# A change to a kernel

A Trainium2 kernel in raw Bass. Each change is traced through the code before it is run; then its result is given, and at the end why.

## The inputs

From the reference program:

~~~python
D_MODEL = 1024
BATCH = 1
SEQ = 512
DEPTH = 1
DEC_BATCH = 8
DEC_SEQ = 16
PAST_LEN = 1024
CHUNK = 64
GM_CHUNK = 128
GM_HEADS = 8
GM_HEAD_DIM = 128
GM_WIDTH = GM_HEADS * GM_HEAD_DIM
SSD_HEADS = 16
SSD_HEAD_DIM = 64
SSD_WIDTH = SSD_HEADS * SSD_HEAD_DIM
SSD_GROUPS = 2
SSD_STATE = 128
CONV_W = 4
CONV_DIM = SSD_WIDTH + 2 * SSD_GROUPS * SSD_STATE
D_MIX = GM_WIDTH + SSD_WIDTH
D_IN_PROJ = 2 * GM_WIDTH + SSD_WIDTH + CONV_DIM + SSD_HEADS
D_FF = 2816
N_MOD = 9
EPS = 1e-6
kernel_name = "hymba_gmlp_ssd_macaron_adaln_stream"
_drawn_inputs = setup_inputs
def setup_inputs(seed: int = 0) -> dict:
    key = jax.random.key(seed)
    ks = jax.random.split(key, 25)
    f32 = jnp.float32
    def nrm(k, shape, s):
        return jax.random.normal(k, shape, f32) * s
    dt0 = jnp.exp(jax.random.uniform(ks[17], (DEPTH, SSD_HEADS), f32, math.log(1e-3), math.log(1e-1)))
    return {
        "x_prompt": nrm(ks[0], (BATCH, SEQ, D_MODEL), 1.0),
        "x_sample": nrm(ks[1], (DEC_BATCH, DEC_SEQ, D_MODEL), 1.0),
        "state_ssm": nrm(ks[2], (DEPTH, DEC_BATCH, SSD_HEADS, SSD_HEAD_DIM, SSD_STATE), 0.1),
        "state_conv": nrm(ks[3], (DEPTH, DEC_BATCH, CONV_W - 1, CONV_DIM), 0.5),
        "c_prompt": nrm(ks[4], (BATCH, D_MODEL), 1.0),
        "c_sample": nrm(ks[5], (DEC_BATCH, D_MODEL), 1.0),
        "w_ada": nrm(ks[6], (DEPTH, D_MODEL, N_MOD * D_MODEL), 0.5 * D_MODEL ** -0.5),
        "b_ada": nrm(ks[7], (DEPTH, N_MOD * D_MODEL), 0.02),
        "norm_g": 1.0 + nrm(ks[8], (DEPTH, 3, D_MODEL), 0.02),
        "ffn_w1": nrm(ks[9], (DEPTH, 2, D_MODEL, 2 * D_FF), D_MODEL ** -0.5),
        "ffn_w2": nrm(ks[10], (DEPTH, 2, D_FF, D_MODEL), D_FF ** -0.5),
        "w_in": nrm(ks[11], (DEPTH, D_MODEL, D_IN_PROJ), D_MODEL ** -0.5),
        "gm_norm_g": 1.0 + nrm(ks[12], (DEPTH, GM_WIDTH), 0.02),
        "gm_ws": nrm(ks[13], (DEPTH, GM_HEADS, GM_CHUNK, GM_CHUNK), GM_CHUNK ** -0.5),
        "gm_b": 1.0 + nrm(ks[14], (DEPTH, GM_HEADS, GM_CHUNK), 0.02),
        "conv_w": nrm(ks[15], (DEPTH, CONV_W, CONV_DIM), CONV_W ** -0.5),
        "conv_b": nrm(ks[16], (DEPTH, CONV_DIM), 0.02),
        "dt_bias": dt0 + jnp.log(-jnp.expm1(-dt0)),
        "a_log": jnp.log(jax.random.uniform(ks[18], (DEPTH, SSD_HEADS), f32, 1.0, 16.0)),
        "d_skip": 1.0 + nrm(ks[19], (DEPTH, SSD_HEADS), 0.1),
        "ssd_norm_g": 1.0 + nrm(ks[20], (DEPTH, SSD_WIDTH), 0.02),
        "w_out": nrm(ks[21], (DEPTH, D_MIX, D_MODEL), D_MIX ** -0.5),
        "final_norm_g": 1.0 + nrm(ks[22], (D_MODEL,), 0.02),
        "w_ada_final": nrm(ks[23], (D_MODEL, 2 * D_MODEL), 0.5 * D_MODEL ** -0.5),
        "b_ada_final": nrm(ks[24], (2 * D_MODEL,), 0.02),
    }
def setup_inputs(seed=0):
    import zlib
    import numpy as np
    out = dict(_drawn_inputs(seed))
    spreads = {}
    factors = {'gm_norm_g': 8.398,
     'gm_b': 46.035,
     'd_skip': 5.295,
     'ssd_norm_g': 32.939,
     'final_norm_g': 2.875,
     'b_ada_final': 2.833}
    for name, (base, spread) in spreads.items():
        noise = np.random.default_rng([zlib.crc32(name.encode()), seed]).standard_normal(out[name].shape)
        drawn = base * np.exp(spread * noise) if base else spread * noise
        out[name] = __import__('jax').numpy.asarray(drawn.astype(out[name].dtype))
    for name, factor in factors.items():
        out[name] = (out[name] * factor).astype(out[name].dtype)
    return out
~~~

## The kernel

This version passes the check below. Parts that the changes do not touch are left out, as marked.

~~~python
import math
from contextlib import ExitStack, contextmanager
import concourse.bass as bass
from concourse import mybir
F32 = mybir.dt.float32
F32R = mybir.dt.float32r
ACT = mybir.ActivationFunctionType
ALU = mybir.AluOpType
AX = mybir.AxisListType
P = 128
D_MODEL = 1024
SEQ = 512
DEC_BATCH = 8
DEC_SEQ = 16
TOK = SEQ + DEC_BATCH * DEC_SEQ
HALF = TOK // 2
BANK = 512
TT = TOK // P
ST = TT - 1
KD = D_MODEL // P
NSTR = 1 + DEC_BATCH
GRP = TOK // DEC_SEQ
D_FF = 2816
# ... lines 24 to 46 left out
TAIL = NSTR * (CONV_W - 1)
R_NORM, R_FINAL, R_SSDN, R_CW, R_CB = 0, 24, 32, 40, 40 + CONV_W * CT
N_PAR = R_CB + CT
H0_RING = 4
# ... lines 51 to 56 stand in the diff
CH_DOWN = (CH_PAIR[0] + PARTS[0], CH_PAIR[1] + PARTS[1])
CH_LAST = ADA_MAIN - CH_PAIR[2]
def trunk_program(nc, x_prompt, x_sample, state_ssm, state_conv, c_prompt, c_sample, w_ada, b_ada, norm_g,
                  ffn_w1, ffn_w2, w_in, gm_norm_g, gm_ws, gm_b, conv_w, conv_b, dt_bias, a_log, d_skip,
                  ssd_norm_g, w_out, final_norm_g, w_ada_final, b_ada_final,
                  y_prompt, y_sample, ssm_prompt, conv_prompt, ssm_sample, conv_sample, gm_v_sample):
    top = ExitStack()
    def sb(name, shape, dt=F32, stack=None):
        return (stack or top).enter_context(nc.sbuf_tensor(name, shape, dt))
    def ps(name, cols):
        return top.enter_context(nc.psum_tensor(name, [P, cols], F32))
    def sem(name):
        return top.enter_context(nc.semaphore(name))
    xT = sb("xT", [P, KD * TOK])
    hn_hi = sb("hn_hi", [P, KD * TOK], F32R)
    hn_lo = sb("hn_lo", [P, KD * TOK], F32R)
# ... lines 73 to 79 left out
    ones_mean = sb("ones_mean", [P, P])
    ones = sb("ones", [P, P])
    upto = sb("upto", [P, 2, P])
    after = sb("after", [P, 2, P])
    stream_of = sb("stream_of", [P, DEC_BATCH])
    rT = sb("rT", [P, TOK])
    ssum = sb("ssum", [P, TOK])
    sq = sb("sq", [P, TOK])
    tmp = [sb(f"tmp{i}", [P, TOK]) for i in range(2)]
    tms = [sb(f"tms{i}", [P, P]) for i in range(2)]
    xadd = sb("xadd", [P, TOK])
# ... lines 91 to 96 stand in the diff
    ada_raw = [sb(f"ada_raw{i}", [P, KD * ADA_COLS], stack=reg) for i in range(ADA_RING)]
    ada_hi = [sb(f"ada_hi{i}", [P, KD * ADA_COLS], F32R, reg) for i in range(2)]
    ada_lo = [sb(f"ada_lo{i}", [P, KD * ADA_COLS], F32R, reg) for i in range(2)]
    ada_row = [sb(f"ada_row{i}", [2 * NSTR, ADA_COLS], stack=reg) for i in range(2)]
    c_row = sb("c_row", [NSTR, D_MODEL], stack=reg)
    c_sil = sb("c_sil", [NSTR, D_MODEL], stack=reg)
# ... lines 103 to 157 left out
    y_row = sb("y_row", [P, TT, D_MODEL], stack=reg)
    y_fm = [sb(f"y_fm{i}", [P, TOK], stack=reg) for i in range(2)]
    reg.close()
    acc = [ps("acc0", 2 * BANK), ps("acc1", 2 * BANK)]
    pB = ps("pB", 2 * BANK)
# ... lines 163 to 168 left out
    c_silu = sem("c_silu")
    c_tr, c_used, c_split = sem("c_tr"), sem("c_used"), sem("c_split")
    par_tr, par_done = sem("par_tr"), sem("par_done")
# ... lines 172 to 177 stand in the diff
    w_in_sb = [sem(f"w_in_sb{i}") for i in range(2)]
    whi_done, wlo_done = sem("whi_done"), sem("wlo_done")
    unit_done = sem("unit_done")
    acc_free = [sem(f"acc_free{i}") for i in range(2)]
    sq_ready, sq_added = sem("sq_ready"), sem("sq_added")
    x_ready = sem("x_ready")
    rms_mm, rms_sqrt, rinv_ready = sem("rms_mm"), sem("rms_sqrt"), sem("rinv_ready")
# ... lines 185 to 214 left out
    of_ready, of_tr, of_done, y_out = sem("of_ready"), sem("of_tr"), sem("of_done"), sem("y_out")
    def halves(t):
        return t[:, :].rearrange("p (h x) -> p h x", h=2)[:, :, 0:HALF]
    def split2(ap):
        return ap.rearrange("p (h x) -> p h x", h=2)
    def tile(t, f):
        return t[:, bass.ds(f * TOK, TOK)]
    def kxn(w, k, n):
        return w[:, 0:k * n].rearrange("p (k n) -> p k n", n=n)
# ... lines 224 to 230 left out
    ch_rows = [pC[0:2 * NSTR, i * BANK:i * BANK + ADA_COLS] for i in range(2)]
# ... lines 232 to 238 left out
    w1 = ffn_w1[0].rearrange("a (k p) n -> a p k n", p=P)
# ... lines 240 to 249 left out
    U_F0 = 0
    U_DT = ffn_units
    U_X = U_DT + 1
# ... lines 253 to 255 left out
    U_OY = U_OG + KD
    U_F1 = U_OY + KD
# ... lines 258 to 274 left out
    class Steps:
        def __init__(self, eng, s):
            self.eng, self.s, self.n, self.i, self.start, self.per = eng, s, 0, None, 0, 0
        def done(self, ins):
            ins.then_inc(self.s, 1)
            self.n += 1
            v = self.n if self.i is None else self.i * self.per + (self.n - self.start * self.per)
            self.eng.wait_ge(self.s, v)
    def repeat(eng, steps, per, start, stop, body):
        if stop - start == 1:
            body(start)
            return
        with eng.Fori(start, stop) as i:
            n0 = steps.n if steps else 0
            if steps:
                steps.i, steps.start, steps.per = i, start, per
            body(i)
            if steps:
                assert steps.n - n0 == per, (steps.n - n0, per)
                steps.n = n0 + per * (stop - start)
                steps.i = None
# ... lines 296 to 304 stand in the diff
        eng.wait_ge(acc_free[p], (n + 1 - p) // 2)
    def wait(eng, s, v):
        if not isinstance(v, int) or v > 0:
            eng.wait_ge(s, v)
    block = top.enter_context(nc.Block())
    @block.sync
    def _(sp):
        def first_col(col):
            return col if isinstance(col, int) else sp.snap(col)
        def load_unit(n, i, rows, col):
            col = first_col(col)
            wait(sp, wlo_done, n - 1 + i * 2)
            k = unit_tiles(n, i)
# ... lines 318 to 324 stand in the diff
                n, h0 = part_unit(u0, part), PART0[part]
# ... lines 326 to 332 stand in the diff
                if u0 == U_F0:
                    have = CH_LAST if part == 2 else kh
                    if part == 0:
                        pair(0, chunk=CH_PAIR[0])
                    repeat(sp, None, 0, int(part == 0), have, lambda i: pair(i, chunk=CH_PAIR[part]))
                elif part == 0:
                    have = kh
                    repeat(sp, None, 0, 0, kh, lambda i: pair(i, chunk=ADA_MAIN, src=wadaf, m0=ADA_MAIN))
# ... lines 341 to 354 left out
        def load_first(m):
            sp.dma_start(kxn(ada_raw[m % ADA_RING], KD, ADA_COLS),
                         wada[:, :, m * ADA_COLS:(m + 1) * ADA_COLS]).then_inc(ada_in[m % ADA_RING], 16)
        sp.dma_start(c_row[0:1, :], c_prompt).then_inc(setup_in, 16)
        sp.dma_start(c_row[1:NSTR, :], c_sample).then_inc(setup_in, 16)
        sp.dma_start(b_row[0:N_MOD * KD, :], b_ada[0].rearrange("(r c) -> r c", c=P)).then_inc(setup_in, 16)
        sp.dma_start(b_row[N_MOD * KD:MODT, :], b_ada_final.rearrange("(r c) -> r c", c=P)).then_inc(setup_in, 16)
        for r, src in ((R_NORM, norm_g[0].rearrange("a (r c) -> (a r) c", c=P)),
# ... lines 363 to 366 left out
            sp.dma_start(p_row[r:r + src.shape[0], :], src).then_inc(setup_in, 16)
        for q, src in enumerate((dt_bias, a_log, d_skip)):
            sp.dma_start(vecs[:, q, :], src[0].partition_broadcast(P)).then_inc(vecs_in, 16)
        for c in range(TT):
            src = x_prompt[0, c * P:(c + 1) * P, :] if c < ST else x_sample.rearrange("b t d -> (b t) d")
# ... lines 372 to 381 stand in the diff
        load_unit(U_DT, 0, win, COL_DT)
        sp.wait_ge(unit_done, U_DT)
        sp.dma_start(st_row[:, :], state_conv[0].rearrange("b k c -> (b k) c")).then_inc(st_in, 16)
        repeat(sp, None, 0, 0, CT // 2, load_two(U_X, win, COL_X))
        load_two(U_Z, win, COL_Z)(0)
        sp.wait_ge(tail_out, 32)
        for j in range(H0_RING):
            sp.dma_start(h0s[j][:, :, :], h0_d[j]).then_inc(h0_in[j], 16)
# ... lines 390 to 392 left out
        for j in range(H0_RING, HP):
            sp.wait_ge(h1_out[j % H0_RING], 16 * (j // H0_RING))
            sp.dma_start(h0s[j % H0_RING][:, :, :], h0_d[j]).then_inc(h0_in[j % H0_RING], 16)
        sp.wait_ge(ssd_over, 1)
        sp.dma_start(wst[:, :, :], ws_t).then_inc(ws_in, 16)
        sp.wait_ge(ws_zero, 1)
        for b in range(DEC_BATCH):
            r = slice(b * DEC_SEQ, (b + 1) * DEC_SEQ)
            sp.dma_start(wsb[r, :, r], ws_t[0:DEC_SEQ, :, 0:DEC_SEQ]).then_inc(ws_blk_in, 16)
        sp.dma_start(gm_g[:, :], gm_norm_g[0].partition_broadcast(P)).then_inc(gm_vec_in, 16)
        sp.dma_start(gm_bias[:, :], gm_b[0].rearrange("h t -> (h t)").partition_broadcast(P)).then_inc(gm_vec_in, 16)
        def vu(i):
            load_unit(U_V + 2, i, win, i * P + (COL_V + P))
            load_unit(U_V + 3, i, win, i * P + (COL_U + P))
        repeat(sp, None, 0, 0, KD - 1, vu)
# ... lines 408 to 413 stand in the diff
        def select(t, pattern, mult, base):
            st.done(nc.gpsimd.affine_select(out=t, in_=t, pattern=pattern, compare_op=ALU.is_ge, fill=0.0,
                                            base=base, channel_multiplier=mult))
        st.done(nc.gpsimd.memset(ident[:, :], 0.0))
# ... lines 418 to 423 stand in the diff
        nc.gpsimd.memset(after[:, :, :], 1.0)
        st.done(nc.gpsimd.memset(stream_of[:, :], 1.0))
# ... lines 426 to 433 left out
        nc.gpsimd.tensor_tensor(out=pairsum[:, :], in0=ident[0:2 * NSTR, 0:NSTR],
                                in1=ident[0:2 * NSTR, NSTR:2 * NSTR], op=ALU.add).then_inc(masks_done, 1)
# ... lines 436 to 452 left out
        pool.wait_ge(unit_done, U_DT)
# ... lines 454 to 466 left out
        def v_store(i):
            pool.wait_ge(vn_ready, i + 1)
            pool.dma_start(gm_v_sample[0].rearrange("b t d -> (b t) d")[:, bass.ds(i * P, P)],
                           xadd[:, ST * P:TT * P]).then_inc(v_out, 16)
        repeat(pool, None, 0, 0, KD, v_store)
# ... lines 472 to 484 stand in the diff
        def unit(n, i, hi, lo, k_ready, ks=None):
            p, kt = n % 2, unit_tiles(n, i)
            wh, wl = kxn(whi[p], kt, P), kxn(wlo[p], kt, P)
            ks = range(kt) if ks is None else ks
            if ks[0] == 0:
                pe.wait_ge(wlo_done, i * 2 + (n + 1))
                wait(pe, acc_free[p], i + n // 2)
            for k in ks:
                k_ready(k)
                for t, (w, a) in enumerate(((wh, hi), (wh, lo), (wl, hi))):
                    for h in range(2):
                        last = mm(acc[p][:, h * BANK:h * BANK + HALF], w[:, k, :],
                                  a[:, k * TOK + h * HALF:k * TOK + (h + 1) * HALF],
# ... lines 498 to 503 stand in the diff
            pe.wait_ge(sq_added, (m + 1) * KD)
            for h in range(2):
                last = mm(pC[:, h * BANK:h * BANK + HALF], ones_mean[:, :], ssum[:, h * HALF:(h + 1) * HALF],
                          start=True, stop=True)
            last.then_inc(rms_mm, 1)
        def to_tokens(out, src, used, v):
            wait(pe, used, v)
# ... lines 511 to 520 left out
        mm(pB[:, BANK + P:BANK + P + N_PAR], p_row[0:N_PAR, :], ident[0:N_PAR, 0:N_PAR],
           start=True, stop=True).then_inc(par_tr, 1)
        for c in range(TT):
            pe.wait_ge(x_in[c], 16)
            wait(pe, xt_done, c - 1)
            for f in range(KD):
                last = nc.tensor.transpose(acc[c % 2][:, f * P:(f + 1) * P], x_row[c][:, f * P:(f + 1) * P],
                                           ident[:, :])
# ... lines 529 to 535 stand in the diff
                              start=(k == 0 and t == 0), stop=(k == KD - 1 and t == 1))
            last.then_inc(ch_mm, 1)
        def chunk_cols(i, m, bank, row):
            pe.wait_ge(ch_row, i + (m + 1))
            for f in range(2):
# ... lines 541 to 550 stand in the diff
        def ffn(u0, m, t0):
            first_one = u0 == U_F0
# ... lines 553 to 562 stand in the diff
                have, chunk = chunks_of(u0, part)
                if have:
                    repeat_peeled(pe, have, lambda i: pair(i, chunk=chunk), n)
                if have < kh:
                    repeat(pe, None, 0, have, kh, pair)
# ... lines 568 to 570 left out
                def down(i, n=n + 2 * kh, part=part):
                    chunk = CH_DOWN[part] if first_one and part < 2 else None
                    unit(n, i, hid_hi, hid_lo, hid_wait)
                    if chunk is not None:
                        chunk_rows(i, chunk, 0, shi, slo)
                    unit(n + 1, i, hid_hi, hid_lo, hid_wait)
                    if chunk is not None:
# ... lines 578 to 587 stand in the diff
                      start=True, stop=True)
        last.then_inc(st_tr, 1)
        pe.wait_ge(st_done, 1)
        def conv_tr_tile(p, i, j, src=None):
            pe.wait_ge(xcv_ready, i * 2 + (j + 1))
            to_tokens(pB, tmp[p] if src is None else src, conv_tr_used, i * 2 + j).then_inc(conv_tr, 1)
        def x_pair(i):
# ... lines 595 to 602 stand in the diff
        evacuated(pe, U_DT)
        for c in range(TT):
            last = mm(pC[:, c * 32:(c + 1) * 32], sq[96:P, c * P:(c + 1) * P], ident[96:P, 96:P],
                      start=True, stop=True)
        last.then_inc(dt_tr, 1)
        repeat(pe, None, 0, 1, XT_ // 2, x_pair)
        for j in range(XT_, CT):
            unit(U_X + j, 0, hn_hi, hn_lo, lambda k: None)
# ... lines 611 to 642 left out
        def seg(s):
            pe.wait_ge(wd_ready, s + 2)
            wait(pe, gexp_done, s)
# ... lines 646 to 649 left out
        def within(s):
            pe.wait_ge(g_ready, s + 1)
            wait(pe, y_done, s)
# ... lines 653 to 657 left out
        for s in range(ST * SSD_G):
# ... lines 659 to 664 left out
            def inner(k, s=s, c=c, g=g):
                if k == KD // 2:
# ... lines 667 to 669 left out
                    else:
                        wait(pe, hst_ready, s)
# ... lines 672 to 674 left out
        pe.wait_ge(hst_ready, ST * SSD_G)
        pe.wait_ge(gexp_done, ST * SSD_G)
# ... lines 677 to 679 left out
        def state_tr(j):
            pe.wait_ge(h0_in[j % H0_RING], 16 * (j // H0_RING + 1))
            wait(pe, h0T_ready, j)
# ... lines 683 to 690 left out
        for j in range(HP):
            g, jj = divmod(j, HP // SSD_G)
            pe.wait_ge(bblk_ready, g + 1)
            wait(pe, h1_ready, j)
# ... lines 695 to 702 left out
            if jj == 0 and g:
                pe.wait_ge(y_done, ST * SSD_G + g)
# ... lines 705 to 712 left out
        def y_tile(k):
# ... lines 714 to 717 left out
            wait(pe, yz_ready, k - 1)
# ... lines 719 to 730 left out
        def mix(h):
            pe.wait_ge(vn_ready, h + 1)
            wait(pe, mix_used, h)
# ... lines 734 to 737 left out
        def vu(i):
# ... lines 739 to 742 left out
            to_tokens(pB, tmp[0], vc_ready, i).then_inc(vt_tr, 1)
# ... lines 744 to 751 left out
        to_tokens(pB, tmp[0], vc_ready, 0).then_inc(vt_tr, 1)
        vu(1)
        repeat(pe, None, 0, 2, KD, vu)
        for d in range(2):
            unit(U_OG + d, 0, gm_hi, gm_lo, lambda k: pe.wait_ge(gm_ready, KD - 1), ks=range(KD - 1))
# ... lines 757 to 766 left out
        def oy(i):
            for d in range(2):
                unit(U_OY + d, i, hn_hi, hn_lo, lambda k: pe.wait_ge(yfm_split, k + 1))
# ... lines 770 to 773 left out
        for f in range(KD):
# ... lines 775 to 777 left out
            to_tokens(acc[f % 2], y_fm[f % 2], of_done, f - 1).then_inc(of_tr, 1)
    @block.scalar
    def _(act):
        st = Steps(act, act_step)
        A = nc.scalar.activation
        def hi(n, i=0):
            if isinstance(i, int) and n + 2 * i >= U_END:
                return
            p, w = n % 2, unit_tiles(n, i) * P
            act.wait_ge(w_in_sb[p], i * 16 + 16 * (n // 2 + 1))
            wait(act, unit_done, i * 2 + (n - 1))
            A(whi[p][:, 0:w], wraw[p][:, 0:w], ACT.Copy).then_inc(whi_done, 1)
        def done(n, i=0):
            act.wait_ge(unit_done, i * 2 + (n + 1))
        def rms_root(m):
            act.wait_ge(rms_mm, m + 1)
            A(split2(rT[:, :]), halves(pC), ACT.Sqrt, bias=eps_t[:, 0:1]).then_inc(rms_sqrt, 1)
        def norm(m, hn0, shift, dst=None):
            for f in range(KD):
                b = modc[:, shift + f, 0:1]
                if dst is None:
# ... lines 799 to 801 left out
                    A(hn_hi[:, f * TOK + SEQ:(f + 1) * TOK], tms[f % 2][:, :], ACT.Copy).then_inc(nhi_ready, 1)
                else:
                    act.wait_ge(prod_ready, prod0[0] + f + 1)
                    wait(act, of_tr, f - 1)
                    A(dst[f % 2][:, 0:SEQ], tmp[f % 2][:, 0:SEQ], ACT.Identity, bias=b)
                    act.wait_ge(tms_ready, tms0[0] + f + 1)
                    A(dst[f % 2][:, SEQ:TOK], tms[f % 2][:, :], ACT.Copy).then_inc(of_ready, 1)
# ... lines 809 to 811 left out
        act.wait_ge(setup_in, 16 * 9)
        A(c_sil[:, :], c_row[:, :], ACT.Silu).then_inc(c_silu, 1)
# ... lines 814 to 820 stand in the diff
              acc[c % 2][:, :].rearrange("p (f t) -> p f t", t=P), ACT.Copy).then_inc(xt_done, 1)
        def chunk_hi(i, m, dst, src):
            A(dst[:, :], src[:, :], ACT.Copy).then_inc(ch_hi, 1)
        def chunk_row(i, m, bank, row):
            act.wait_ge(ch_mm, i + (m + 1))
            A(row[:, :], ch_rows[bank], ACT.Copy).then_inc(ch_row, 1)
        for c in range(TT):
# ... lines 828 to 841 stand in the diff
            act.wait_ge(s_in, i * 16 + 16 * (m - ADA_FIRST + 1))
            if not (isinstance(i, int) and m == ADA_FIRST):
                act.wait_ge(ch_mm, i + m)
            chunk_hi(i, m, shi, sraw)
        def stream_row(i, m):
            if not (isinstance(i, int) and m == ADA_FIRST):
                act.wait_ge(ch_tr, i + m)
            chunk_row(i, m, 0, srow)
        def ffn(u0, t0, squares):
            first_one = u0 == U_F0
            for part, kh in enumerate(PARTS):
                n = part_unit(u0, part)
                h0 = t0 + PART0[part]
# ... lines 855 to 861 stand in the diff
                    hi(n + 2, i)
                    if chunk is not None:
                        stream_row(i, chunk)
                    evacuated(act, n + 1, i)
                    A(tile(hid_hi, i), hidp[:, :], ACT.Copy).then_inc(hhi_ready, 1)
                have, chunk = chunks_of(u0, part)
# ... lines 868 to 873 left out
                def down(i, n=n, last=(part == 2), part=part):
# ... lines 875 to 877 left out
                    for d in range(2):
# ... lines 879 to 881 left out
                        if last:
                            act.wait_ge(x_ready, i * 2 + (x0[0] + d + 1))
                            act.wait_ge(sq_added, i * 2 + (squares + d))
                            A(sq[:, :], tile(xT, i * 2 + d), ACT.Square).then_inc(sq_ready, 1)
                repeat(act, None, 0, 0, KD // 2 - 1, down)
# ... lines 887 to 901 stand in the diff
        act.wait_ge(st_tr, 1)
        A(stT[:, :, :], pB[:, 0:CT * 24].rearrange("p (j r) -> p j r", r=24), ACT.Copy).then_inc(st_done, 1)
        def xbc(n, i, j, last=False):
            p = n % 2
            b = j % 2
            hi(n + 1, i)
            done(n, i)
            wait(act, conv_done, i * 2 + (j - 1))
            A(xpad[b][:, 3:3 + HALF], acc[p][:, 0:HALF], ACT.Copy)
            A(xpad[b][:, 3 + HALF:PAD_P], acc[p][:, BANK:BANK + SEQ - HALF], ACT.Copy)
            A(by_stream(xpad[b][:, PAD_P:PAD], PAD_S)[:, :, 3:PAD_S],
              by_stream(acc[p][:, BANK + SEQ - HALF:BANK + HALF]), ACT.Copy).then_inc(acc_free[p], 1)
            act.wait_ge(conv_done, i * 2 + (j + 1))
            if j < XT_:
                dst = tmp[b]
                wait(act, conv_tr, i * 2 + (j - 1))
# ... lines 918 to 922 left out
        def conv_out(i, j):
# ... lines 924 to 928 left out
            A(dst, pB[:, 0:TOK].rearrange("p (c n) -> p c n", c=TT), ACT.Copy).then_inc(conv_tr_used, 1)
# ... lines 930 to 944 left out
        A(dt_e[:, :], dt_e[:, :], ACT.Ln, bias=1.0).then_inc(dt_e_ready, 1)
        act.wait_ge(tail_tr, 1)
        A(tail_row[:, 0:2 * BANK], acc[1][0:TAIL, :], ACT.Copy)
        A(tail_row[:, 2 * BANK:CONV_DIM], pC[0:TAIL, 0:CONV_DIM - 2 * BANK], ACT.Copy).then_inc(tail_done, 1)
# ... lines 949 to 953 left out
        def decay(s):
            act.wait_ge(seg_done, s + 1)
            wait(act, y_mm, s)
            A(gd[:, :, :].rearrange("p a b -> p (a b)"), pB[:, :], ACT.Exp).then_inc(gexp_done, 1)
        def silu_z(j):
            n = U_Z + j
            done(n)
            A(split2(tile(zs, j)), halves(acc[n % 2]), ACT.Silu).then_inc(acc_free[n % 2], 1)
# ... lines 962 to 968 left out
        for q in range(2):
            A(hout[q], pB[:, q * BANK:(q + 1) * BANK], ACT.Copy).then_inc(hout_ready, 1)
        for j in range(HP):
            act.wait_ge(h0_tr, j + 1)
            wait(act, ys_mm, j)
            A(h0T[:, :, :].rearrange("p a b -> p (a b)"), acc_h0[:, :], ACT.Copy).then_inc(h0T_ready, 1)
            if j < SSD_G:
                decay(ST * SSD_G + j)
        def v_stats(h):
            act.wait_ge(vc_ready, h + 1)
            A(sq[:, :], tmp[1][:, :], ACT.Square).then_inc(vsq_ready, 1)
            act.wait_ge(vvar_ready, h + 1)
            A(stat[:, 3, :], stat[:, 2, :], ACT.Sqrt, bias=eps_t[:, 0:1], scale=1.0 / P).then_inc(vstd_ready, 1)
        def gm_hi_part(h):
            act.wait_ge(gmp_ready, h + 1)
            A(tile(gm_hi, h), gmp[:, :], ACT.Copy).then_inc(gmhi_ready, 1)
        def vu(i):
            first = not after_first(i)
            hi(U_V + 1, i)
            if first:
                for j in range(KD):
                    act.wait_ge(yz_ready, j + 1)
                    wait(act, sq_added, 2 * KD + j)
                    A(sq[:, :].rearrange("p (c n) -> p c n", c=TT), ytm3[:, :, j * P:(j + 1) * P], ACT.Square
                      ).then_inc(sq_ready, 1)
# ... lines 994 to 996 left out
            wait(act, vt_tr, i)
            A(split2(tmp[0][:, :]), halves(acc[U_V % 2]), ACT.Gelu_apprx_tanh).then_inc(acc_free[U_V % 2], 1)
# ... lines 999 to 1005 left out
            A(split2(gu[:, :]), halves(acc[(U_V + 1) % 2]), ACT.Gelu_apprx_tanh).then_inc(acc_free[(U_V + 1) % 2], 1)
# ... lines 1007 to 1015 left out
        for f in range(KD):
            act.wait_ge(yp_ready, f + 1)
            A(tile(hn_hi, f), tmp[f % 2][:, :], ACT.Copy).then_inc(yhi_ready, 1)
            if f + 2 < KD:
                hi(U_OG + f + 4)
        for f in range(KD):
            if f:
                hi(U_OY + f + 1)
            act.wait_ge(x_ready, x0[0] + f + 1)
# ... lines 1025 to 1030 stand in the diff
        rms_root(4)
        act.wait_ge(mod_ready, 3)
        norm(4, 0, 9 * KD, y_fm)
    @block.vector
    def _(dve):
        V = nc.vector
        st = Steps(dve, dve_step)
        def lo(n, i=0):
            if isinstance(i, int) and n + 2 * i >= U_END:
                return
            p, w = n % 2, unit_tiles(n, i) * P
            dve.wait_ge(whi_done, i * 2 + (n + 1))
            V.tensor_tensor(out=wlo[p][:, 0:w], in0=wraw[p][:, 0:w], in1=whi[p][:, 0:w].bitcast(F32),
                            op=ALU.subtract).then_inc(wlo_done, 1)
        def done(n, i=0):
            dve.wait_ge(unit_done, i * 2 + (n + 1))
        def add_gated(n, i, f, q, count_x):
# ... lines 1048 to 1056 left out
            else:
                st.done(ins)
        def add_square(k, fresh=False):
            dve.wait_ge(sq_ready, k + 1)
            V.tensor_tensor(out=ssum[:, :], in0=ssum[:, :], in1=sq[:, :], op=ALU.add).then_inc(sq_added, 1)
# ... lines 1062 to 1068 stand in the diff
                V.scalar_tensor_tensor(out=tmp[f % 2][:, 0:SEQ], in0=xT[:, f * TOK:f * TOK + SEQ],
                                       scalar=modc[:, scale + f, 0:1], in1=rT[:, 0:SEQ],
# ... lines 1071 to 1076 stand in the diff
                    prod(f + 1)
                if not to_hn and f:
                    result(f - 1)
                if not to_hn:
# ... lines 1081 to 1085 left out
                V.tensor_tensor(out=hn_lo[:, b:c], in0=tms[f % 2][:, :], in1=hn_hi[:, b:c].bitcast(F32),
                                op=ALU.subtract).then_inc(hn_ready, 1)
            nhi0[0] += KD
        nhi0 = [0]
        dve.wait_ge(c_used, 1)
        V.tensor_tensor(out=c_hl[:, :, NSTR:2 * NSTR], in0=pB[:, 0:KD * NSTR].rearrange("p (k c) -> p k c", c=NSTR),
                        in1=c_hl[:, :, 0:NSTR].bitcast(F32), op=ALU.subtract).then_inc(c_split, 1)
        dve.wait_ge(par_tr, 1)
        V.tensor_copy(b_col[:, :], pB[:, BANK:BANK + MODT])
# ... lines 1095 to 1101 stand in the diff
            dve.wait_ge(ch_tr, i + (m + 1))
            b = b_col[:, bass.ds(i * 2 + 2 * m, 2)].unsqueeze(2).broadcast_to([P, 2, NSTR])
            V.tensor_tensor(out=modc[:, bass.ds(i * 2 + 2 * m, 2), :],
# ... lines 1105 to 1114 stand in the diff
            g = par[:, row:row + KD].unsqueeze(2).broadcast_to([P, KD, NSTR])
            v = modc[:, scale:scale + KD, :]
            return V.scalar_tensor_tensor(out=v, in0=v, scalar=1.0, in1=g, op0=ALU.add, op1=ALU.mult)
# ... lines 1118 to 1125 left out
        dve.wait_ge(ch_sum, ADA_FIRST)
        norm_scale(R_NORM, KD).then_inc(mod_ready, 1)
        def ffn(u0, q, t0, sq0):
            first_one = u0 == U_F0
            for part, kh in enumerate(PARTS):
                n = part_unit(u0, part)
                h0 = t0 + PART0[part]
# ... lines 1133 to 1139 stand in the diff
                    wait(dve, hid_ready, i + h0)
                    V.tensor_tensor(out=split2(hidp[:, :]), in0=split2(silg[:, :]), in1=halves(acc[(n + 1) % 2]),
                                    op=ALU.mult).then_inc(acc_free[(n + 1) % 2], 1)
                    dve.wait_ge(hhi_ready, i + (h0 + 1))
                    V.tensor_tensor(out=tile(hid_lo, i), in0=hidp[:, :], in1=tile(hid_hi, i).bitcast(F32),
                                    op=ALU.subtract).then_inc(hid_ready, 1)
# ... lines 1146 to 1168 left out
                def down(i, n=n, last=last, part=part):
                    chunk = CH_DOWN[part] if first_one and part < 2 else None
                    if chunk is not None:
                        chunk_lo(i, chunk, slo, sraw, shi)
                    for d in range(2):
                        lo(n + d + 1, i)
                        add_gated(n + d, i, i * 2 + d, q, last)
                        if last:
                            add_square(i * 2 + (sq0 + d))
                    if chunk is not None:
# ... lines 1179 to 1192 stand in the diff
            lo(n + 1, i)
            V.tensor_copy(by_stream(xpad[b][:, PAD_P:PAD], PAD_S)[:, :, 0:3],
                          stT[:, bass.ds(i * 2 + j, 1), :].rearrange("p a (b k) -> p (a b) k", k=3))
# ... lines 1196 to 1198 left out
            st.done(V.tensor_copy(t[:, 3:TAIL].rearrange("p (b k) -> p b k", k=3),
                                  by_stream(xpad[b][:, PAD_P:PAD], PAD_S)[:, :, DEC_SEQ:PAD_S]))
            wait(dve, xcv_ready, i * 2 + j)
# ... lines 1202 to 1222 left out
        V.tensor_tensor(out=by_tile(dt_z), in0=pC[:, 0:TT * 32].rearrange("p (c h) -> p c h", h=32)[:, :, 16:32],
                        in1=per_head[0], op=ALU.add).then_inc(dt_z_ready, 1)
        st.done(V.tensor_scalar(out=vecs[:, 1, :], in0=vecs[:, 1, :], scalar1=-1.0, scalar2=None, op0=ALU.mult))
        dve.wait_ge(dt_e_ready, 1)
        st.done(V.scalar_tensor_tensor(out=dt_v[:, :], in0=dt_z[:, :], scalar=0.0, in1=dt_e[:, :],
                                       op0=ALU.max, op1=ALU.add))
        st.done(V.tensor_tensor(out=by_tile(dt_a), in0=by_tile(dt_v), in1=per_head[1], op=ALU.mult))
        heads = lambda ap: ap.rearrange("p (h x) -> p h x", x=HDIM)
        wide = lambda ap: ap.unsqueeze(2).broadcast_to([P, HG, HDIM])
        def parts(s):
            c, g = divmod(s, SSD_G)
            return c, g, c * HEADS + g * HG, ytm3[:, c, g * BANK:(g + 1) * BANK]
        def make_wd(s):
            c, g, h0, x = parts(s)
            wait(dve, seg_done, s)
# ... lines 1238 to 1240 left out
        def make_xdt(s):
            c, g, h0, x = parts(s)
            wait(dve, y_mm, s)
            st.done(V.tensor_tensor(out=heads(xdt), in0=heads(x), in1=wide(dt_v[:, h0:h0 + HG]), op=ALU.mult))
            V.tensor_tensor(out=heads(xds), in0=heads(xdt), in1=wide(expo[:, 1, h0:h0 + HG]), op=ALU.mult)
        def make_g(s):
            c, g, h0, x = parts(s)
# ... lines 1248 to 1250 left out
            wait(dve, y_done, s)
# ... lines 1252 to 1255 left out
        def add_before(s):
            c, g, h0, x = parts(s)
# ... lines 1258 to 1261 left out
        def add_within(s):
            c, g, h0, x = parts(s)
            dve.wait_ge(y_mm, s + 1)
            V.tensor_tensor(out=x, in0=yt2, in1=pC[:, 0:BANK], op=ALU.add).then_inc(y_done, 1)
# ... lines 1266 to 1277 left out
        for s in range(ST * SSD_G):
            c, g, h0, x = parts(s)
            wait(dve, st_mm, s)
# ... lines 1281 to 1294 left out
            if c:
                V.tensor_tensor(out=hs, in0=hs, in1=pC[:, BANK:2 * BANK], op=ALU.add).then_inc(hst_ready, 1)
            else:
                V.tensor_copy(hs, pC[:, BANK:2 * BANK]).then_inc(hst_ready, 1)
# ... lines 1299 to 1344 left out
        lo(U_V + 1)
        dve.wait_ge(hout_out, 32)
        st.done(V.memset(ssum[:, :], 0.0))
        for j in range(KD):
            dve.wait_ge(yt_tr, j + 1)
# ... lines 1350 to 1356 stand in the diff
        dve.wait_ge(ws_tr, 1)
        for kind, src in enumerate((pB, pC)):
# ... lines 1359 to 1363 left out
        def v_norm(h):
# ... lines 1365 to 1377 left out
            wait(dve, v_out, h * 16)
            wait(dve, mix_mm, h)
# ... lines 1380 to 1382 left out
        def gm_out(h):
            bias = gm_bias[:, bass.ds(h * P, P)]
# ... lines 1385 to 1407 left out
        lo(U_OG + 2)
        dve.wait_ge(v_out, 16 * KD)
        add_gated(U_OG, 0, 0, 1, False)
        lo(U_OG + 3)
        add_gated(U_OG + 1, 0, 1, 1, False)
# ... lines 1413 to 1418 stand in the diff
                                   ).then_inc(yp_ready, 1)
            dve.wait_ge(yhi_ready, f + 1)
            V.tensor_tensor(out=tile(hn_lo, f), in0=tmp[f % 2][:, :], in1=tile(hn_hi, f).bitcast(F32), op=ALU.subtract
                            ).then_inc(yfm_split, 1)
            if f + 2 < KD:
                lo(U_OG + f + 4)
                add_gated(U_OG + f + 2, 0, f + 2, 1, False)
        for f in range(KD):
            if f:
# ... lines 1428 to 1433 stand in the diff
        r_of(4)
        dve.wait_ge(mod_ready, 3)
        def result(f):
            dve.wait_ge(of_tr, f + 1)
            V.tensor_copy(y_row[:, :, f * P:(f + 1) * P], acc[f % 2][:, 0:TOK].rearrange("p (c n) -> p c n", c=TT)
                          ).then_inc(of_done, 1)
        norm(9 * KD, 10 * KD, to_hn=False)
# ... lines 1441 to 1465 left out
~~~

## The check

Each version is built for the chip and then run in the instruction-level simulator with its race detector on. The run must end, and the outputs must be finite and agree with the reference within bounds. A version can fail by a data race, a semaphore race, a deadlock, NaN or inf, wrong values, a read of memory that it has not written, or a refusal by the build. The simulator fills memory that was never written with NaN and refuses most reads of bytes that still belong to an earlier tile. The race detector takes semaphore waits and drains, with what follows from them, as order. Queue order serves between TensorE's matmuls and transposes, except in the row-tile case below; on another engine it does not order a compute instruction's write after an earlier compute instruction's read, whatever the distance. It also counts as data races, when nothing orders them, two engines on one PSUM bank and 32-partition quadrant, reads included; two matmuls from different row tiles of one tiling mode into one bank and quadrant; and two Pool instructions in which different Q7 cores both read or both write the same 16 partitions, the cores being counted from each operand's start partition. A wait on an engine's compute instruction covers its earlier compute instructions. Most reads of SBUF or PSUM bytes last written under another tensor's name are refused, padding included.

## Change 1, to the kernel above

~~~diff
--- before.py
+++ after.py
@@ -51,6 +51,7 @@
 ADA_COLS = 2 * P
 ADA_FIRST = 2 * D_MODEL // ADA_COLS
 ADA_RING = 4
+RMS0_AT = ADA_FIRST // 2
 ADA_MAIN = N_MOD * D_MODEL // ADA_COLS
 ADA_ALL = (N_MOD + 2) * D_MODEL // ADA_COLS
 CH_PAIR = (ADA_FIRST, ADA_FIRST + PARTS[0] + KD // 2, ADA_FIRST + PARTS[0] + PARTS[1] + KD)
@@ -91,6 +92,7 @@
     eps_t = sb("eps_t", [P, 1])
     c_hl = sb("c_hl", [P, KD, 2 * NSTR], F32R)
     b_col = sb("b_col", [P, MODT])
+    c_f32 = sb("c_f32", [P, KD, 2 * NSTR])
     pairsum = sb("pairsum", [2 * NSTR, NSTR])
     vecs = sb("vecs", [P, 3, HEADS])
     reg = ExitStack()
@@ -172,6 +174,7 @@
     xt_tr, xt_done = sem("xt_tr"), sem("xt_done")
     ada_in = [sem(f"ada_in{i}") for i in range(ADA_RING)]
     s_in = sem("s_in")
+    ada_hi_done, ada_lo_done = sem("ada_hi_done"), sem("ada_lo_done")
     ch_hi, ch_lo = sem("ch_hi"), sem("ch_lo")
     ch_mm, ch_row, ch_tr, ch_sum = sem("ch_mm"), sem("ch_row"), sem("ch_tr"), sem("ch_sum")
     mod_ready = sem("mod_ready")
@@ -296,9 +299,10 @@
     def after_first(i):
         return not isinstance(i, int) or i > 0
     def repeat_peeled(eng, stop, body, n):
-        if n == 0:
+        peel = n in (U_F0, U_F1)
+        if peel:
             body(0)
-        repeat(eng, None, 0, int(n == 0), stop, body)
+        repeat(eng, None, 0, int(peel), stop, body)
     def evacuated(eng, n, i=0):
         eng.wait_ge(acc_free[n % 2], i + (n // 2 + 1))
     def all_evacuated(eng, p, n):
@@ -318,7 +322,7 @@
             sp.dma_start(kxn(wraw[n % 2], k, P), rows[:, :, bass.ds(col, P)]).then_inc(w_in_sb[n % 2], 16)
         def load_chunk(i, m, src, m0):
             col = first_col(i * ADA_COLS + (m - m0) * ADA_COLS)
-            sp.wait_ge(ch_lo, i + m)
+            wait(sp, ch_lo, i + (m - ADA_FIRST))
             sp.dma_start(kxn(sraw, KD, ADA_COLS), src[:, :, bass.ds(col, ADA_COLS)]).then_inc(s_in, 16)
         def load_ffn(u0, a):
             for part, kh in enumerate(PARTS):
@@ -326,7 +330,7 @@
                 def pair(i, n=n, h0=h0, part=part, chunk=None, src=wada, m0=0):
                     if not isinstance(i, int) or n + i > U_F0:
                         load_unit(n, i, w1[a], i * P + h0 * P)
-                    load_unit(n + 1, i, w1[a], i * P + (D_FF + h0 * P))
+                        load_unit(n + 1, i, w1[a], i * P + (D_FF + h0 * P))
                     if chunk is not None:
                         load_chunk(i, chunk, src, m0)
                 have = 0
@@ -372,10 +376,14 @@
             sp.dma_start(x_row[c][:, :], src).then_inc(x_in[c], 16)
         for m in range(ADA_RING):
             load_first(m)
+        load_unit(U_F0, 0, w1[0], 0)
+        load_unit(U_F0 + 1, 0, w1[0], D_FF)
         for m in range(ADA_RING, ADA_FIRST):
-            sp.wait_ge(ch_lo, m + 1 - ADA_RING)
+            if (m - ADA_RING) % 2:
+                sp.wait_ge(ch_mm, m + 1 - ADA_RING)
+            else:
+                sp.wait_ge(ada_lo_done, (m - ADA_RING) // 2 + 1)
             load_first(m)
-        load_unit(U_F0, 0, w1[0], 0)
         sp.wait_ge(ch_tr, ADA_FIRST)
         sp.wait_ge(xt_tr, TT)
         load_ffn(U_F0, 0)
@@ -408,6 +416,13 @@
         repeat(sp, None, 0, 0, KD // 2, load_two(U_OG, wout[:, 0:KD, :], 0))
         repeat(sp, None, 0, 0, KD // 2, load_two(U_OY, wout[:, KD:2 * KD, :], 0))
         load_ffn(U_F1, 1)
+        for f in range(KD):
+            sp.wait_ge(of_done, f + 1)
+            cols = slice(f * P, (f + 1) * P)
+            sp.dma_start(y_prompt[0].rearrange("(c p) d -> p c d", p=P)[:, :, cols],
+                         y_row[:, 0:ST, cols]).then_inc(y_out, 16)
+            sp.dma_start(y_sample.rearrange("b t d -> (b t) d")[:, cols], y_row[:, ST, cols]).then_inc(y_out, 16)
+        sp.wait_ge(y_out, 2 * 16 * KD)
     @block.gpsimd
     def _(pool):
         st = Steps(pool, pool_step)
@@ -418,6 +433,7 @@
         st.done(nc.gpsimd.affine_select(out=ident[:, :], in_=ident[:, :], pattern=[[-1, P]],
                                         compare_op=ALU.not_equal, fill=1.0, base=0, channel_multiplier=1))
         nc.gpsimd.memset(ones[:, :], 1.0)
+        nc.gpsimd.memset(c_f32[:, :, :], 0.0)
         nc.gpsimd.memset(ones_mean[:, :], 1.0 / D_MODEL)
         nc.gpsimd.memset(eps_t[:, :], EPS)
         nc.gpsimd.memset(upto[:, :, :], 1.0)
@@ -472,13 +488,6 @@
         pool.wait_ge(v_out, 16 * KD)
         norm_samples(3, lambda f: pool.wait_ge(hn_ready, 2 * KD + f + 1), 6 * KD, 7 * KD)
         norm_samples(4, lambda f: pool.wait_ge(of_ready, f + 1), 9 * KD, 10 * KD)
-        for f in range(KD):
-            pool.wait_ge(of_done, f + 1)
-            cols = slice(f * P, (f + 1) * P)
-            pool.dma_start(y_prompt[0].rearrange("(c p) d -> p c d", p=P)[:, :, cols],
-                           y_row[:, 0:ST, cols]).then_inc(y_out, 16)
-            pool.dma_start(y_sample.rearrange("b t d -> (b t) d")[:, cols], y_row[:, ST, cols]).then_inc(y_out, 16)
-        pool.wait_ge(y_out, 2 * 16 * KD)
     @block.tensor
     def _(pe):
         mm = nc.tensor.matmul
@@ -498,6 +507,10 @@
                                   start=(k == 0 and t == 0), stop=(k == kt - 1 and t == 2))
             if ks[-1] == kt - 1:
                 last.then_inc(unit_done, 1)
+        def two_units(n, k_ready):
+            for k in range(KD):
+                for d in range(2):
+                    unit(n + d, 0, hn_hi, hn_lo, k_ready, ks=(k,))
         def hn_wait(m):
             return lambda k: pe.wait_ge(hn_ready, m * KD + k + 1)
         def rms(m):
@@ -529,7 +542,7 @@
             last.then_inc(xt_tr, 1)
         pe.wait_ge(c_split, 1)
         def chunk_rows(i, m, bank, wh, wl):
-            pe.wait_ge(ch_lo, i + (m + 1))
+            pe.wait_ge(ch_lo, i + (m + 1 - ADA_FIRST))
             for k in range(KD):
                 for t, w in enumerate((wh, wl)):
                     last = mm(ch_rows[bank], c_hl[:, k, :], kxn(w, KD, ADA_COLS)[:, k, :],
@@ -541,10 +554,28 @@
                 last = mm(ch_cols[bank][:, f * NSTR:(f + 1) * NSTR], row[:, f * P:(f + 1) * P], pairsum[:, :],
                           start=True, stop=True)
             last.then_inc(ch_tr, 1)
+        def first_rows(m):
+            if m % 2:
+                pe.wait_ge(ada_in[m % ADA_RING], 16 * (m // ADA_RING + 1))
+                parts = [(c_f32, ada_raw[m % ADA_RING])]
+            else:
+                pe.wait_ge(ada_lo_done, m // 2 + 1)
+                parts = [(c_hl, ada_hi[m // 2 % 2]), (c_hl, ada_lo[m // 2 % 2])]
+            for k in range(KD):
+                for t, (c, w) in enumerate(parts):
+                    last = mm(ch_rows[m % 2], c[:, k, :], kxn(w, KD, ADA_COLS)[:, k, :],
+                              start=(k == 0 and t == 0), stop=(k == KD - 1 and t == len(parts) - 1))
+            last.then_inc(ch_mm, 1)
         for m in range(ADA_FIRST + 1):
+            if m == RMS0_AT:
+                pe.wait_ge(sq_added, KD)
+                for h in range(2):
+                    last = mm(acc[0][:, h * BANK:h * BANK + HALF], ones_mean[:, :], ssum[:, h * HALF:(h + 1) * HALF],
+                              start=True, stop=True)
+                last.then_inc(rms_mm, 1)
             if m < ADA_FIRST:
                 wait(pe, ch_row, m - 1)
-                chunk_rows(0, m, m % 2, ada_hi[m % 2], ada_lo[m % 2])
+                first_rows(m)
             if m:
                 wait(pe, ch_sum, m - 2)
                 chunk_cols(0, m - 1, (m - 1) % 2, ada_row[(m - 1) % 2])
@@ -553,10 +584,15 @@
             for part, kh in enumerate(PARTS):
                 n = part_unit(u0, part)
                 def pair(i, n=n, chunk=None):
-                    unit(n, i, hn_hi, hn_lo, hn_wait(m))
+                    first_pair = not after_first(i) and n == u0
+                    if first_pair:
+                        two_units(n, hn_wait(m))
+                    else:
+                        unit(n, i, hn_hi, hn_lo, lambda k: None)
                     if chunk is not None:
                         chunk_rows(i, chunk, 0, shi, slo)
-                    unit(n + 1, i, hn_hi, hn_lo, lambda k: None)
+                    if not first_pair:
+                        unit(n + 1, i, hn_hi, hn_lo, lambda k: None)
                     if chunk is not None:
                         pe.wait_ge(ch_sum, i + chunk)
                         chunk_cols(i, chunk, 0, srow)
@@ -578,10 +614,10 @@
                         pe.wait_ge(ch_sum, i + chunk)
                         chunk_cols(i, chunk, 0, srow)
                 repeat(pe, None, 0, 0, KD // 2, down)
-        rms(0)
+        pe.wait_ge(rms_sqrt, 1)
         ffn(U_F0, 0, 0)
         rms(1)
-        unit(U_DT, 0, hn_hi, hn_lo, hn_wait(1))
+        two_units(U_DT, hn_wait(1))
         pe.wait_ge(st_in, 16)
         for j in range(CT):
             last = mm(pB[:, j * 24:(j + 1) * 24], st_row[0:24, j * P:(j + 1) * P], ident[0:24, 0:24],
@@ -595,8 +631,6 @@
             if after_first(i):
                 unit(U_X, i, hn_hi, hn_lo, lambda k: None)
                 conv_tr_tile(1, i, -1)
-            else:
-                unit(U_X, i, hn_hi, hn_lo, lambda k: None)
             unit(U_X + 1, i, hn_hi, hn_lo, lambda k: None)
             conv_tr_tile(0, i, 0)
         x_pair(0)
@@ -814,7 +848,9 @@
         act.wait_ge(vecs_in, 48)
         st.done(A(vecs[:, 1, :], vecs[:, 1, :], ACT.Exp))
         act.wait_ge(c_tr, 1)
-        A(c_hl[:, :, 0:NSTR], pB[:, 0:KD * NSTR].rearrange("p (k c) -> p k c", c=NSTR), ACT.Copy).then_inc(c_used, 1)
+        c_cols = pB[:, 0:KD * NSTR].rearrange("p (k c) -> p k c", c=NSTR)
+        A(c_hl[:, :, 0:NSTR], c_cols, ACT.Copy).then_inc(c_used, 1)
+        A(c_f32[:, :, 0:NSTR], c_cols, ACT.Copy)
         def copy_x(c):
             act.wait_ge(xt_tr, c + 1)
             A(xT[:, :].rearrange("p (f t) -> p f t", t=TOK)[:, :, c * P:(c + 1) * P],
@@ -828,14 +864,21 @@
             copy_x(c)
         act.wait_ge(xt_done, TT)
         for m in range(ADA_FIRST):
-            act.wait_ge(ada_in[m % ADA_RING], 16 * (m // ADA_RING + 1))
-            wait(act, ch_mm, m - 1)
-            chunk_hi(0, m, ada_hi[m % 2], ada_raw[m % ADA_RING])
-            wait(act, sq_added, m)
-            A(sq[:, :], tile(xT, m), ACT.Square).then_inc(sq_ready, 1)
+            if m == RMS0_AT:
+                hi(U_F0)
+                act.wait_ge(rms_mm, 1)
+                A(split2(rT[:, :]), halves(acc[0]), ACT.Sqrt, bias=eps_t[:, 0:1]).then_inc(rms_sqrt, 1)
+            if m % 2 == 0:
+                act.wait_ge(ada_in[m % ADA_RING], 16 * (m // ADA_RING + 1))
+                wait(act, ch_mm, m - 3)
+                A(ada_hi[m // 2 % 2][:, :], ada_raw[m % ADA_RING][:, :], ACT.Copy).then_inc(ada_hi_done, 1)
+            for f in range(m * KD // RMS0_AT, min((m + 1) * KD // RMS0_AT, KD)):
+                wait(act, sq_added, f)
+                A(sq[:, :], tile(xT, f), ACT.Square).then_inc(sq_ready, 1)
             if m:
                 wait(act, ch_tr, m - 2)
                 chunk_row(0, m - 1, (m - 1) % 2, ada_row[(m - 1) % 2])
+        hi(U_F0 + 1)
         act.wait_ge(ch_tr, ADA_FIRST - 2)
         chunk_row(0, ADA_FIRST - 1, (ADA_FIRST - 1) % 2, ada_row[(ADA_FIRST - 1) % 2])
         def stream_hi(i, m):
@@ -855,7 +898,8 @@
                 def pair(i, n=n, h0=h0, chunk=None):
                     if chunk is not None:
                         stream_hi(i, chunk)
-                    hi(n + 1, i)
+                    if after_first(i) or n != u0:
+                        hi(n + 1, i)
                     done(n, i)
                     wait(act, hid_ready, i + h0)
                     A(split2(silg[:, :]), halves(acc[n % 2]), ACT.Silu).then_inc(acc_free[n % 2], 1)
@@ -887,15 +931,13 @@
                 down(KD // 2 - 1)
             x0[0] += KD
         x0 = [0]
-        hi(U_F0)
-        rms_root(0)
         act.wait_ge(mod_ready, 1)
         norm(0, 0, 0)
         ffn(U_F0, 0, KD)
+        hi(U_DT + 1)
         rms_root(1)
         act.wait_ge(mod_ready, 2)
         norm(1, 0, 3 * KD)
-        hi(U_DT + 1)
         done(U_DT)
         A(sq[96:P, :].rearrange("p (h x) -> p h x", h=2), halves(acc[U_DT % 2])[96:P], ACT.Copy
           ).then_inc(acc_free[U_DT % 2], 1)
@@ -1025,6 +1067,7 @@
             wait(act, sq_added, 3 * KD + f)
             A(sq[:, :], tile(xT, f), ACT.Square).then_inc(sq_ready, 1)
         x0[0] += KD
+        hi(U_F1 + 1)
         rms_root(3)
         norm(3, 0, 6 * KD)
         ffn(U_F1, FF_TILES, 4 * KD)
@@ -1062,7 +1105,6 @@
         def r_of(m):
             dve.wait_ge(rms_sqrt, m + 1)
             V.reciprocal(out=rT[:, :], in_=rT[:, :]).then_inc(rinv_ready, 1)
-            st.done(V.memset(ssum[:, :], 0.0))
             dve.wait_ge(rinv_ready, m + 1)
         def norm(shift, scale, to_hn=True):
             def prod(f):
@@ -1071,6 +1113,8 @@
                                        op0=ALU.mult, op1=ALU.mult).then_inc(prod_ready, 1)
             prod(0)
             for f in range(KD):
+                if f == 1 and to_hn:
+                    st.done(V.memset(ssum[:, :], 0.0))
                 if f + 1 < KD:
                     if f >= 1:
                         dve.wait_ge(*((hn_ready, nhi0[0] + f) if to_hn else (of_ready, f)))
@@ -1095,7 +1139,7 @@
         st.done(V.tensor_copy(par[:, :], pB[:, BANK + P:BANK + P + N_PAR]))
         st.done(V.memset(ssum[:, :], 0.0))
         def chunk_lo(i, m, dst, raw, hi_half):
-            dve.wait_ge(ch_hi, i + (m + 1))
+            dve.wait_ge(ch_hi, i + (m + 1 - ADA_FIRST))
             V.tensor_tensor(out=dst[:, :], in0=raw[:, :], in1=hi_half[:, :].bitcast(F32), op=ALU.subtract
                             ).then_inc(ch_lo, 1)
         def chunk_sum(i, m, bank):
@@ -1105,10 +1149,18 @@
                             in0=ch_cols[bank].rearrange("p (f c) -> p f c", c=NSTR), in1=b, op=ALU.add
                             ).then_inc(ch_sum, 1)
         for m in range(ADA_FIRST):
-            chunk_lo(0, m, ada_lo[m % 2], ada_raw[m % ADA_RING], ada_hi[m % 2])
-            add_square(m)
+            if m == RMS0_AT:
+                lo(U_F0)
+                r_of(0)
+            if m % 2 == 0:
+                dve.wait_ge(ada_hi_done, m // 2 + 1)
+                V.tensor_tensor(out=ada_lo[m // 2 % 2][:, :], in0=ada_raw[m % ADA_RING][:, :],
+                                in1=ada_hi[m // 2 % 2][:, :].bitcast(F32), op=ALU.subtract).then_inc(ada_lo_done, 1)
+            for f in range(m * KD // RMS0_AT, min((m + 1) * KD // RMS0_AT, KD)):
+                add_square(f)
             if m > 1:
                 chunk_sum(0, m - 2, m % 2)
+        lo(U_F0 + 1)
         for m in (ADA_FIRST - 2, ADA_FIRST - 1):
             chunk_sum(0, m, m % 2)
         def norm_scale(row, scale):
@@ -1133,7 +1185,8 @@
                 def pair(i, n=n, h0=h0, chunk=None):
                     if chunk is not None:
                         chunk_lo(i, chunk, slo, sraw, shi)
-                    lo(n + 1, i)
+                    if after_first(i) or n != u0:
+                        lo(n + 1, i)
                     lo(n + 2, i)
                     done(n + 1, i)
                     evacuated(dve, n, i)
@@ -1179,14 +1232,12 @@
                         chunk_sum(i, chunk, 0)
                 repeat(dve, st, 0 if last else 2, 0, KD // 2 - 1, down)
                 down(KD // 2 - 1)
-        lo(U_F0)
-        r_of(0)
         dve.wait_ge(mod_ready, 1)
         norm(0, KD)
         ffn(U_F0, 0, 0, KD)
+        lo(U_DT + 1)
         r_of(1)
         norm(3 * KD, 4 * KD)
-        lo(U_DT + 1)
         dve.wait_ge(st_done, 1)
         def xbc(n, i, j):
             b = j % 2
@@ -1350,7 +1401,9 @@
             V.tensor_tensor(out=ytm3[:, :, j * P:(j + 1) * P],
                             in0=(pB, pC)[j % 2][:, 0:TOK].rearrange("p (c n) -> p c n", c=TT),
                             in1=zs3[:, j, :, :], op=ALU.mult).then_inc(yz_ready, 1)
-            add_square(2 * KD + j)
+            if j:
+                add_square(2 * KD + j - 1)
+        add_square(3 * KD - 1)
         lo(U_V + 2)
         for i in range(H0_RING):
             dve.wait_ge(h1_out[i], 16 * (HP // H0_RING))
@@ -1413,6 +1466,8 @@
         r_of(2)
         for f in range(KD):
             wait(dve, yfm_split, f - 1)
+            if f == 1:
+                st.done(V.memset(ssum[:, :], 0.0))
             v3 = tmp[f % 2][:, :].rearrange("p (c n) -> p c n", c=TT)
             V.scalar_tensor_tensor(out=v3, in0=ytm3[:, :, f * P:(f + 1) * P], scalar=par[:, R_SSDN + f:R_SSDN + f + 1],
                                    in1=rT[:, :].rearrange("p (c n) -> p c n", c=TT), op0=ALU.mult, op1=ALU.mult
@@ -1428,6 +1483,7 @@
                 lo(U_OY + f + 1)
             add_gated(U_OY + f, 0, f, 1, True)
             add_square(3 * KD + f)
+        lo(U_F1 + 1)
         r_of(3)
         norm(6 * KD, 7 * KD)
         ffn(U_F1, 2, FF_TILES, 4 * KD)
~~~

### Trace

1. Hunk by hunk.
- RMS0_AT = 8 // 2 = 4.
- c_f32 is added, [P, 8, 18] fp32, 576 bytes per partition.
- Semaphores ada_hi_done and ada_lo_done are added.
- repeat_peeled peels for U_F0 and U_F1.
- load_chunk, chunk_rows and chunk_lo count from ADA_FIRST.
- SP loads U_F0 and U_F0+1 right after the first four ada chunks, paces chunks 4 to 7 on ada_lo_done or ch_mm, and takes over the y stores from Pool.
- Pool memsets c_f32.
- PE gets two_units and first_rows, an early rms into acc[0], the paired first FFN units and a paired U_DT/U_X.
- ACT copies pB into c_f32 a second time, squares two tiles per trip, takes the root at m = 4, and moves hi() calls.
- DVE does the matching lo(), r_of(0) and add_square moves, moves the ssum memset into norm at f == 1, and delays add_square by one in the yz loop.

2. SP ring. For m=4 the wait is `ada_lo_done` ≥ 1, which covers the ACT and DVE reads of ada_raw[0]. For m=5 it is `ch_mm` ≥ 2, PE's read of raw[1]. For m=6 it is ada_lo_done ≥ 2, and for m=7 ch_mm ≥ 4. Each matches the last reader of that slot, since odd chunks are read by PE alone.

3. Pairs of hi/lo. ada_hi[m//2%2] at m=4 is slot 0, last read by PE's rows of m=0. `wait(act, ch_mm, m - 3)` gives 1, which is that read. At m=6 it gives 3, the rows of m=2. DVE's write of ada_lo follows ada_hi_done, so it inherits the same order. The slots are safe.

4. Does the m = 4 block deadlock? PE waits sq_added ≥ 8. ACT squares tiles 0-1, 2-3, 4-5, 6-7 at m=0..3, and DVE adds them on the same trips. ACT's row copy at m=3 needs ch_mm ≥ 3 and ch_tr ≥ 1; PE has issued both before m=4. DVE at m=3 runs chunk_sum(1), which needs ch_tr ≥ 2, and PE issues columns 1 at m=2. ACT then runs hi(U_F0), whose load SP issued before chunk 4, and waits rms_mm ≥ 1. DVE's lo(U_F0) follows whi_done, and r_of(0) follows rms_sqrt. No cycle appears. At m=7, ch_row ≥ 6 comes from ACT's trip m=6. That runs too.

5. The early rms writes acc[0], which copy_x read last at c=4. The squares of xT come after `act.wait_ge(xt_done, TT)`, so sq_added ≥ 8 implies those reads are over. Unit 0 writes acc[0] after `pe.wait_ge(rms_sqrt, 1)`, so the root has read it. Closed.

6. c_f32 contents. Columns 9:18 must be zero, since pairsum adds row r and row r+9. The Pool memset stands before the masks_done increment. PE's use of ident in the c_sil transposes is in left-out lines, so the wait there is not visible. ACT's write follows c_tr. Is the write ordered before PE's first odd read at m=1? PE has waited ada_lo_done ≥ 1 at m=0, DVE's instruction there follows ada_hi_done ≥ 1, and that ACT instruction stands after the c_f32 copy. The SBUF bytes are ordered. The operands are both fp32, 18 stationary columns and 256 moving columns into one bank, which is the same kind as the existing ones_mean by ssum matmul.

7. The other side of that copy is its source. ACT now issues
`A(c_hl[:, :, 0:NSTR], c_cols, ACT.Copy).then_inc(c_used, 1)`
`A(c_f32[:, :, 0:NSTR], c_cols, ACT.Copy)`
with c_cols = pB[:, 0:72], bank 0 of pB, all four quadrants. The first copy raises c_used to 1. DVE's stream has `dve.wait_ge(c_used, 1)` and then `V.tensor_tensor(out=c_hl[:, :, NSTR:...], in0=pB[:, 0:KD * NSTR]...`. That too reads pB bank 0, columns 0 to 71, on 128 partitions.

8. Does anything put the second ACT read and the DVE read in order? DVE's wait is met by the first ACT instruction, and a wait covers earlier ACT instructions, not the later one. The second copy carries no increment and has no wait in front of it; nothing separates the two A calls. DVE raises c_split after its read, and only PE is shown waiting on it (`pe.wait_ge(c_split, 1)`). ACT's next waits are of the xt_tr kind in copy_x, all after the copy. So ACT and DVE read one bank and the same quadrants with no order either way. The Trainium skill's PSUM page states that such a pair raises PSUM_COLLISION, read with read included, and that colliding readers mostly get wrong data. The check counts this pair as a data race. Before the change only one ACT read of c_cols stood there, and c_used fenced it.

9. Remaining places. U_DT = 2·22 + 3·8 = 68, so two_units writes acc[0] and acc[1] in separate banks. U_X waits wlo_done ≥ 70. hi(69) needs unit_done ≥ 68 and a load that SP issues after unit_done ≥ 68, so nothing there waits on unit 68 itself. For U_F1, hi(U_F1 + 1) needs unit_done of U_F1, met when the OY units end.

10. The ssum memset at f == 1 comes after rms_sqrt, hence after PE's read. For the first FFN the next writer of ssum is DVE itself, past st.done. In the yz loop, ACT's square j waits sq_added 16+j, and DVE gives that after yz j; the last add is outside the loop, so all eight are counted.

11. The y stores on SP wait `of_done` f+1 and write from y_row in SBUF; the final wait of 256 equals 16 stores by 16. Loading wraw[1] earlier may meet an alias with x_row or another region, but those allocations are left out and give no verdict.

12. Weighing. Values, counts and slots trace through on the printed lines, and no cycle is found. The unordered pair on pB bank 0 is independent of schedule, sits in the setup phase and is met very early. The forecast is a data race between ACT's added copy into c_f32 and DVE's subtraction that makes the low half of c_hl, both reading pB bank 0.

Verdict before the run: it fails with a data race (chance of passing: 4 in 100).

### Result

The version failed with a data race.

~~~text
PsumBankConflict: PSUM bank conflict (core 0): DVE READ(pB) and the earlier Activation READ(pB) both use PSUM bank 4, partitions 0-31, and nothing orders them: the earlier instruction is Activation instruction #4 and engine DVE is only synchronized with Activation instructions through #3.
Prior Instruction I-5311 : ACT Activation out=[dt.float32@c_f32_set:[[144, 128], [18, 8], [1, 9]]] in=[dt.float32@pB_set:[[1024, 128], [1, 72]], 0, 1, 0] func=ActivationFunctionType.Copy 
Current Instruction I-6636 : DVE TensorTensor wait:S[c_used]>=1 out=[dt.float32r@c_hl_set+9:[[144, 128], [18, 8], [1, 9]]] in=[dt.float32@pB_set:[[1024, 128], [1, 72]], dt.float32@c_hl_set:[[144, 128], [18, 8], [1, 9]]] op=AluOpType.subtract  update:S[c_split]++1
~~~

## Trying a fix

Step 8 found this fault: Activation instruction #4 is the added copy into `c_f32`, and `c_used` covers ACT only through #3. The repair must make DVE's wait cover both reads of `pB` bank 4; moving the one increment to the later copy supplies that without a new semaphore.

~~~diff
--- before.py
+++ after.py
@@ -850,6 +850,6 @@
         act.wait_ge(c_tr, 1)
         c_cols = pB[:, 0:KD * NSTR].rearrange("p (k c) -> p k c", c=NSTR)
-        A(c_hl[:, :, 0:NSTR], c_cols, ACT.Copy).then_inc(c_used, 1)
-        A(c_f32[:, :, 0:NSTR], c_cols, ACT.Copy)
+        A(c_hl[:, :, 0:NSTR], c_cols, ACT.Copy)
+        A(c_f32[:, :, 0:NSTR], c_cols, ACT.Copy).then_inc(c_used, 1)
         def copy_x(c):
             act.wait_ge(xt_tr, c + 1)
~~~

`c_used` still reaches 1, now after the second copy. Since a wait covers ACT's earlier instructions, DVE's subtraction follows both reads and also the write of the high half that it takes as input. Neither copy waits on DVE, so no cycle arises. The remaining risk is a hidden fault in left-out allocations, chiefly the early load of `wraw[1]`; the printed counts traced cleanly, so passing is likely. Chance of passing: 88 in 100.

The patched version passed the check.

The run confirms that with `c_used` on the later copy both ACT reads of `pB` come before DVE's, and that no second fault shows in the simulator; the patched version was not run on a chip. The word "must" in the try is too strong: `c_used` left on the first copy, with ACT waiting for `c_split` before the copy into `c_f32`, would also put the two reads in order. The patch cures the fault and keeps every part of the change. It gives up only the overlap of DVE's subtraction with the `c_f32` copy, which is the overlap that raced.

## Why change 1 failed

The deciding rule is on the Trainium skill's PSUM page and in the check's text: two engines on one bank and quadrant need an order even when both only read. Before change 1 the single ACT read of these columns carried `c_used` itself, so DVE's wait covered it.

A chip is exposed too: the page's measurements cover ScalarE-read with VectorE-read. Whether these short reads overlap in time is not run.

The trace in hindsight. The forecast of the trace was right, and steps 7 and 8 decided it. Recounted: 72 columns, 576 bytes, `ch_mm` thresholds 1 and 3 at m=4 and m=6, `U_X`'s `wlo_done` threshold of 70, and 16 stores by 16 making 256. Step 6 left the masks wait, step 11 the region aliases, and step 9's unit count 68 uses left-out part definitions. The failure alone does not settle all of these. The patched version keeps all of those changes, so its pass settles those doubts for the simulator.

To carry over. When a change adds a PSUM access after the instruction that carries the semaphore, check whether the engine released by that semaphore touches the same bank and quadrant, even if both only read.
